# A change to a kernel

A Trainium2 kernel in raw Bass. Each change is traced through the code before it is run; then its result is given, and at the end why.

## The inputs

From the reference program:

~~~python
D_MODEL = 1024
BATCH = 1
SEQ = 512
DEPTH = 2
DEC_BATCH = 8
DEC_SEQ = 16
PAST_LEN = 256
CHUNK = 64
N_A = DEPTH // 2
N_B = DEPTH - N_A
HEAD_A = 64
H_A = D_MODEL // HEAD_A
LORA_DECAY = 64
LORA_AAA = 64
LORA_GATE = 128
HEAD_B = 64
H_B = D_MODEL // HEAD_B
D_B = H_B * HEAD_B
D_FF = -(-8 * D_MODEL // (3 * 256)) * 256
QBLK = 128
RMS_EPS = 1e-5
GN_EPS = 64e-5
SCALE = HEAD_B ** -0.5
F32 = jnp.float32
kernel_name = 'rwkv7_fox_yoco_stream_step'
_drawn_inputs = setup_inputs
def setup_inputs(seed: int = 0) -> dict:
    key = jax.random.key(seed)
    ks = iter(jax.random.split(key, 48))
    nrm = lambda shape, scale: scale * jax.random.normal(next(ks), shape, jnp.float32)
    uni = lambda shape, lo, hi: jax.random.uniform(next(ks), shape, jnp.float32, lo, hi)
    D = D_MODEL
    return {
        'x_prompt': nrm((BATCH, SEQ, D), 1.0),
        'x_sample': nrm((DEC_BATCH, DEC_SEQ, D), 1.0),
        'state_shift': nrm((N_A, DEC_BATCH, D), 1.0),
        'state_wkv': nrm((N_A, DEC_BATCH, H_A, HEAD_A, HEAD_A), 0.5),
        'cache_k': nrm((DEC_BATCH, PAST_LEN, H_B, HEAD_B), 1.0),
        'cache_v': nrm((DEC_BATCH, PAST_LEN, H_B, HEAD_B), 1.0),
        'cache_logf': jax.nn.log_sigmoid(uni((DEC_BATCH, PAST_LEN, H_B), 1.0, 4.0)),
        'ln1_g': 1.0 + nrm((DEPTH, D), 0.02),
        'ln2_g': 1.0 + nrm((DEPTH, D), 0.02),
        'w_gate': nrm((DEPTH, D, D_FF), D ** -0.5),
        'w_up': nrm((DEPTH, D, D_FF), D ** -0.5),
        'w_down': nrm((DEPTH, D_FF, D), D_FF ** -0.5),
        'mu': uni((N_A, 6, D), 0.0, 1.0),
        'w_r': nrm((N_A, D, D), D ** -0.5),
        'w_k': nrm((N_A, D, D), D ** -0.5),
        'w_v': nrm((N_A, D, D), D ** -0.5),
        'w_o': nrm((N_A, D, D), D ** -0.5),
        'w0': uni((N_A, D), -5.0, 1.0),
        'w1': nrm((N_A, D, LORA_DECAY), D ** -0.5),
        'w2': nrm((N_A, LORA_DECAY, D), 0.1 * LORA_DECAY ** -0.5),
        'a0': nrm((N_A, D), 0.5),
        'a1': nrm((N_A, D, LORA_AAA), D ** -0.5),
        'a2': nrm((N_A, LORA_AAA, D), 0.1 * LORA_AAA ** -0.5),
        'g1': nrm((N_A, D, LORA_GATE), D ** -0.5),
        'g2': nrm((N_A, LORA_GATE, D), LORA_GATE ** -0.5),
        'k_k': 0.85 + nrm((N_A, D), 0.02),
        'k_a': 1.0 + nrm((N_A, D), 0.02),
        'r_k': nrm((N_A, H_A, HEAD_A), 0.1),
        'lnx_g': 1.0 + nrm((N_A, D), 0.02),
        'lnx_b': nrm((N_A, D), 0.02),
        'kv_g': 1.0 + nrm((D,), 0.02),
        'w_kvf': nrm((D, 2 * D_B + H_B), D ** -0.5),
        'b_f': uni((H_B,), 1.0, 4.0),
        'w_q': nrm((N_B, D, D_B), D ** -0.5),
        'w_ob': nrm((N_B, D_B, D), D_B ** -0.5),
        'final_g': 1.0 + nrm((D,), 0.02),
    }
def setup_inputs(seed=0):
    import zlib
    import numpy as np
    out = dict(_drawn_inputs(seed))
    spreads = {}
    factors = {'ln2_g': 2.987,
     'w1': 8.0,
     'w2': 8.0,
     'k_k': 8.794,
     'k_a': 2.703,
     'lnx_g': 4.817,
     'lnx_b': 4.442,
     'kv_g': 2.771,
     'final_g': 8.655,
     'cache_k': 3.299,
     'cache_v': 2.954,
     'cache_logf': 8.0}
    for name, (base, spread) in spreads.items():
        noise = np.random.default_rng([zlib.crc32(name.encode()), seed]).standard_normal(out[name].shape)
        drawn = base * np.exp(spread * noise) if base else spread * noise
        out[name] = __import__('jax').numpy.asarray(drawn.astype(out[name].dtype))
    for name, factor in factors.items():
        out[name] = (out[name] * factor).astype(out[name].dtype)
    return out
~~~

## The kernel

This version passes the check below. Parts that the changes do not touch are left out, as marked.

~~~python
import numpy as np
D = 1024
P = 128
NF = D // P
TP = 512
NS = 8
TS = 16
T = TP + NS * TS
HALF = T // 2
NT = T // P
NPT = TP // P
HD = 64
NH = D // HD
PAST = 256
# ... lines 15 to 33 left out
def tables():
# ... lines 35 to 38 left out
    row, col = np.arange(P)[:, None], np.arange(P)[None, :]
# ... lines 40 to 47 left out
    half = np.arange(P // 2)[None, :]
# ... lines 49 to 67 left out
def chunk_stream():
# ... lines 69 to 72 left out
    def ffn(layer):
        out, at = [], 0
# ... lines 75 to 84 left out
def build(nc, src, dst):
# ... lines 86 to 88 left out
    MUL, ADD, SUB, MAX = ALU.mult, ALU.add, ALU.subtract, ALU.max
# ... lines 90 to 94 left out
        def __call__(self, name, shape, dt=F32, rows=P):
# ... lines 96 to 141 left out
    first = Space(work_at, rings_at)
# ... lines 143 to 197 left out
    key_t = Space(rkv_at, rkv_end)("key_t", [NF, T])
    query_t = Space(rkv_at + 4 * NF * T, rkv_end)("query_t", [NF, T])
# ... lines 200 to 202 left out
    o_tok = past("o_tok", [2, P])
# ... lines 204 to 218 left out
    row_sum = fox("row_sum", [4, 2])
    row_inv = fox("row_inv", [6, 2])
# ... lines 221 to 225 left out
    prob_t = ring5("prob_t", [2, 2, TP])
    prob3 = Space(low_wa_at, rkv_at)("prob3", [2, TP])
    probs = (prob0, prob1, prob2, prob3)
    decay_prompt = nc.dram_tensor("decay_prompt", (NH, TP), F32, kind="Internal").ap()
    decay_rows = nc.dram_tensor("decay_rows", (NH * TS, P), F32, kind="Internal").ap()
    ps = nc.alloc_psum_tensor("ps", [P, 8, 512], F32)
    def tab(name, rows=P):
# ... lines 233 to 239 left out
    ident = tab("ident")
    def pair_of(bank, rows=P, n=HALF):
# ... lines 242 to 245 left out
    def S(name):
        if name not in semaphores:
            semaphores[name] = nc.alloc_semaphore(name)
        return semaphores[name]
    bank_filled = [nc.alloc_semaphore(f"bank{b}_filled") for b in range(8)]
    bank_read = [nc.alloc_semaphore(f"bank{b}_read") for b in range(8)]
    uses, owner, place = [0] * 8, [None] * 8, {}
    def take(key, bank, width=1):
        waits = sorted({owner[b] for b in range(bank, bank + width) if owner[b] is not None})
        place[key] = (bank, uses[bank], waits)
        uses[bank] += 1
        for b in range(bank, bank + width):
            owner[b] = (bank, uses[bank])
    def claim(pe, key):
        for bank, n in place[key][2]:
            pe.wait_ge(bank_read[bank], n)
        return place[key][0]
    def fill(mm, key):
        mm.then_inc(bank_filled[place[key][0]], 1)
    def filled(eng, key):
        bank, n, _ = place[key]
        eng.wait_ge(bank_filled[bank], n + 1)
        return bank
    def read(ins, key):
        ins.then_inc(bank_read[place[key][0]], 1)
    def emptied(eng, key):
        bank, n, _ = place[key]
        eng.wait_ge(bank_read[bank], n + 1)
    def emptied_at(*key):
        bank, n, _ = place[key]
        return bank_read[bank], n + 1
    def filled_at(*key):
        bank, n, _ = place[key]
# ... lines 279 to 281 left out
    for n, (w, i, _) in enumerate(stream):
        first_of.setdefault(w, n)
    C_R, C_L, C_K, C_V, C_O = (first_of[w] for w in ("w_r", "w_lora", "w_k", "w_v", "w_o"))
# ... lines 285 to 287 left out
    def lin_plan(c, n=4):
        flipped = C_KV <= c < C_F
        for q in range(n):
            take(("lin", c, q), (c + flipped) % 2 * 4 + q)
    RING_SLOT, RING_BEFORE, RING_LOADS = {}, {}, {}
    newest, loads = [None, None], [0, 0]
    for c in range(len(stream)):
        if c != C_L:
            at = (c + (C_K <= c < C_O)) % 2
            loads[at] += 1
            RING_SLOT[c], RING_BEFORE[c], RING_LOADS[c] = at, newest[at], loads[at]
            newest[at] = c
# ... lines 300 to 310 left out
    def rms_plan(j, c):
        take(("rms", j), 2 if c % 2 and c != C_KV else 6, 2)
    def ffn_plan(l):
        for part, tiles in enumerate(FFT):
# ... lines 315 to 318 left out
            for mc in range(D // CW):
                for q in range(4):
                    take(("down", l, part, mc, q), (mc % 2) * 4 + q)
    take(("rms", 0), 6, 2)
    for c in range(C_R, C_L):
        if c - C_R >= 2:
            take(("low", c - C_R - 2), c % 2 * 4 + 2, 2)
        lin_plan(c)
    take(("low", 2), 2, 2)
    for c in range(C_K, C_V):
        lin_plan(c)
    for c in range(C_V, C_O):
        lin_plan(c, 3)
        if c == C_V:
            take(("zw", 0), 2, 2)
            take(("za", 0), 6, 2)
        if c == C_V + 1:
            take(("ss", 0), 6, 2)
# ... lines 337 to 340 left out
    for n in range(NPT):
        for j, step in enumerate(("pre", "u", "out")):
            STEPS[3 * (n + 1) + j].append((step, n))
    for k, step, hh in ((4, "s_from", 0), (6, "s_pre", 0), (7, "s_u", 0), (9, "s_out", 0), (14, "s_state", 0)):
        STEPS[k].append((step, hh))
# ... lines 346 to 351 left out
    def gram_plan(f, u):
        for hh in range(2):
            take(("gram", f, hh, u), 4 + hh)
    for u in range(NT):
        gram_plan(0, u)
    for i in range(NF + 1):
        for k in range(SLOTS if i < NF else LAST_SLOTS):
            if tile_of(i):
                phase, n = PHASES[k]
                for part in PARTS:
                    if phase == "add":
                        for hh in range(2):
                            take(("add", i, part, hh, n), 2 * part + hh)
                    else:
                        take((phase, i, part, n), 2 * part + (phase == "off"))
            if tile_of(i + 1) and k == 0:
                take(("zw", i + 1), 4, 2)
                take(("za", i + 1), 6, 2)
            if tile_of(i) and k == 1:
                take(("bk_tok", i, 0), 4)
                take(("bk_tok", i, 1), 5)
            if tile_of(i + 1) and k == 1:
                take(("ss", i + 1), 6, 2)
            if tile_of(i) and k == 2:
                take(("bk_tok", i, 2), 4)
            if tile_of(i - 1):
                for step, n in STEPS[k]:
                    if step == "out":
                        take(("y", i - 1, n), 5)
                        take(("state", i - 1, n), 6)
                    elif step in ("pre", "u"):
                        take((step, i - 1, n), 4)
                    elif step == "s_state":
                        for g, bank in enumerate((4, 7)):
                            take(("s_state", i - 1, g), bank)
                    else:
                        take((step, i - 1), 5 if step == "s_out" else 7)
            if tile_of(i) and k == 10:
                take(("bonus", i), 7)
            if tile_of(i + 1) and k >= FIRST_GRAM:
                gram_plan(i + 1, k - FIRST_GRAM)
            if i < NF and tile_of(i - 2) and k in OUTPUT_AT:
                take((OUTPUT_AT[k], i - 2), 6, 2)
            if i == NF and k in LAST_OUTPUT_AT:
                take(LAST_OUTPUT_AT[k], 0, 2)
            if i == NF and k in (3, 11):
                for q in range(2):
                    take(("lin", C_O, q if k == 3 else 2 + q), 2 + q if k == 3 else q)
    for q in range(4):
        if q == 2:
            take(("y_t", NF - 1), 6, 2)
        take(("lin", C_O + 1, q), 4 + q)
    for c in range(C_O + 2, C_O + 4):
        for q in range(4):
            take(("lin", c, q), (c + 1) % 2 * 4 + q)
    ffn_plan(0)
    for c in range(C_KV, C_KV + 4):
        lin_plan(c)
        if c == C_KV:
            rms_plan(2, C_KV)
    for c in range(C_KV + 4, C_KV + 8):
        lin_plan(c, 3)
# ... lines 414 to 425 stand in the diff
        kind, _, n = UNITS[i]
        return PAST + P if kind == "s" else (n + 1) * P
    def is_sample(i):
        return UNITS[i][0] == "s"
# ... lines 430 to 449 stand in the diff
    take(("rms", 4), 6, 2)
    USERS = ["r", "w", "a", "g", "k", "v", "o", "ffn0_raw", "ffn0", "kv_raw", "kv", "q", "ob", "ffn1_raw", "ffn1"]
    use = {n: i for i, n in enumerate(USERS)}
    def x_of(user):
        if user == "o":
            return x_hi, r_lo
        return (y_hi, y_lo) if user in ("w", "a", "g") else (x_hi, x_lo)
    class Chain:
        def __init__(self, eng, name):
            self.eng, self.sem, self.n = eng, S(name), 0
        def mark(self, ins):
            ins.then_inc(self.sem, 1)
# ... lines 462 to 464 left out
        def __call__(self, ins):
            self.mark(ins)
            self.wait()
    def made(c):
        return c + 1 if c < C_L else c
    def load_chunk(sp, c):
        w, i, n = stream[c]
        slot = RING_SLOT[c]
        if RING_BEFORE[c] is not None:
            sp.wait_ge(S("w_lo_made"), made(RING_BEFORE[c]))
        sp.dma_start(raw[:, slot, 0:n], src[w][i]).then_inc(S(f"raw{slot}_in"), 16)
    def load_lora(sp):
        w, i, _ = stream[C_L]
# ... lines 478 to 501 left out
    def make_hi(act, c):
# ... lines 503 to 505 left out
        if RING_BEFORE[c] is not None:
            wait_chunk_used(act, RING_BEFORE[c])
        act.activation(w_hi[:, slot, 0:n], raw[:, slot, 0:n], ACT.Copy).then_inc(S("w_hi_made"), 1)
    def make_lo(dve, c):
        n = stream[c][2]
        dve.wait_ge(S("w_hi_made"), made(c))
# ... lines 512 to 523 left out
    def make_lora_hi(act):
        act.wait_ge(S("lora_in"), 16)
        act.activation(lora_hi[:, :, :], lora_raw[:, :, :], ACT.Copy).then_inc(S("lora_hi_made"), 1)
# ... lines 527 to 535 left out
    def pe_features(pe, c, user):
        pe.wait_ge(S("w_lo_made"), made(c))
        if c in FIRST_CHUNKS or LAST_CHUNKS.get(user) == c:
# ... lines 539 to 542 left out
        for q in range(4):
# ... lines 544 to 548 left out
            fill(mm, ("lin", c, q))
    def pe_by_tiles(pe, c, user, k0, k1):
        last = LAST_CHUNKS.get(user) == c
        hi, lo = chunk_views(c)
        if k0 == 0:
            pe.wait_ge(S("w_lo_made"), made(c))
        for k in range(k0, k1):
            wait_split(pe, user, k)
            for q in range(4):
# ... lines 558 to 560 left out
                mm = three(pe, ps[:, place[("lin", c, q)][0], 0:HALF], hi[:, k, mt * P:(mt + 1) * P],
                           lo[:, k, mt * P:(mt + 1) * P], x_of(user)[0][:, k, t0:t0 + HALF], x_of(user)[1][:, k, t0:t0 + HALF],
                           k == 0, k == NF - 1)
                if k == NF - 1:
                    fill(mm, ("lin", c, q))
                elif last and q == 3:
                    mm.then_inc(S("tile_released"), 1)
    def pe_part(pe, c, user, ks, qs):
        hi, lo = chunk_views(c)
        xh, xl = x_of(user)
        for k in ks:
            if k == 0:
                pe.wait_ge(S("w_lo_made"), made(c))
# ... lines 574 to 582 left out
    def pe_tokens(pe, c, user):
        pe.wait_ge(S("w_lo_made"), made(c))
# ... lines 585 to 610 left out
    def pe_pair(pe, key, c, width, user, m0=0):
# ... lines 612 to 614 left out
        else:
            pe.wait_ge(S("w_lo_made"), made(c))
            hi, lo = chunk_views(c, NF, width)
        xh, xl = x_of(user)
        bank = claim(pe, key)
# ... lines 620 to 628 left out
    def act_x_hi(act, user, k, source, source_made, scale=1.0):
        act.wait_ge(*source_made)
        before = [u for u in USERS[:use[user]] if x_of(u)[0] is x_of(user)[0]]
# ... lines 632 to 635 left out
        act.activation(x_of(user)[0][:, k, :], source, ACT.Copy, scale=scale).then_inc(S("x_hi_made"), 1)
# ... lines 637 to 666 left out
    def act_root(act, j, chain, inv, tmp):
        emptied(act, ("rms", j))
        chain(act.activation(inv[:, :], tmp[:, :], ACT.Ln))
        act.activation(inv[:, :], inv[:, :], ACT.Exp, scale=-0.5).then_inc(S("root_made"), 1)
# ... lines 671 to 682 left out
        bank = claim(pe, ("rms", j))
# ... lines 684 to 687 left out
    def dve_square_sum(dve, j, k0, k1, sq, tmp):
        for k in range(max(1, k0), k1):
# ... lines 690 to 692 left out
            dve.tensor_tensor(tmp[:, :], sq[:, 0, :] if k == 1 else tmp[:, :], sq[:, k % 2, :], ADD).then_inc(S("summed"), 1)
    def dve_rms(dve, j, chain, inv, tmp, tmp2):
        bank = filled(dve, ("rms", j))
# ... lines 696 to 720 left out
    def pe_ffn(pe, l):
        for part, tiles in enumerate(FFT):
# ... lines 723 to 728 left out
            for mc in range(D // CW):
                for kc in range(2):
                    c = C_DN[l][part] + 2 * mc + kc
                    pe.wait_ge(S("w_lo_made"), made(c))
# ... lines 733 to 748 left out
    def act_ffn(act, l, chain):
        for part, tiles in enumerate(FFT):
            for pair in range(tiles // 2):
# ... lines 752 to 762 left out
                for q in range(5):
# ... lines 764 to 766 left out
                    if q < 4 and raw:
# ... lines 768 to 770 left out
                        act.activation(gate_e[:, q % 2, :], gate_t[:, q, :], ACT.Exp, scale=-1.0).then_inc(S("gate_exp"), 1)
# ... lines 772 to 869 left out
        bank = filled(dve, key)
# ... lines 871 to 877 left out
    def act_first(act, chain):
        act_rms(act, 0, chain, squares0, rms_inv0, rms_tmp0)
        act.wait_ge(S("shift_tab_in"), 16)
        act.activation(xn[:, :, NG - NS:, 0], shift_tab[:, :, :], ACT.Copy).then_inc(S("before_made"), 1)
# ... lines 882 to 888 left out
        act.activation(shift_out[:, :, :], xn[:, :, NG - NS - 1:, TS], ACT.Copy).then_inc(S("shift_out_made"), 1)
# ... lines 890 to 948 left out
        key = ("low", m)
        bank = filled(act, key)
# ... lines 951 to 963 left out
    def dve_first(dve, chain):
# ... lines 965 to 967 left out
        dve.tensor_scalar(one_minus_mu[:, :, :], vec[:, mu0:mu0 + 6, :], -1.0, 1.0, MUL, ADD).then_inc(S("one_minus_mu_made"), 1)
# ... lines 969 to 971 left out
        for k in range(NF + 2):
            if k < NF:
                dve.scalar_tensor_tensor(xn[:, k, :, 1:], by_streams(h[:, k, :]), col("ln1_0", k), by_streams(rms_inv0[:, :]), MUL, MUL)
                dve.scalar_tensor_tensor(xn[:, k, 1:NG - NS, 0], h[:, k, TS - 1:TP - 1:TS], col("ln1_0", k),
                                         rms_inv0[:, TS - 1:TP - 1:TS], MUL, MUL).then_inc(S("normed"), 1)
# ... lines 977 to 996 left out
        dve.reciprocal(low_g[:, :], low_g[:, :]).then_inc(S("low_g_made"), 1)
# ... lines 998 to 1000 left out
        for hh in range(2):
# ... lines 1002 to 1017 left out
    def dve_mix(dve, mi, k):
        e = NF * mi + k
        dve.wait_ge(S("kept"), e + 1)
        dve.scalar_tensor_tensor(by_streams(mix_at(e)), xn[:, k, :, 0:TS], col(f"mu{MIXES[mi][1]}", k), by_streams(mix_at(e)),
                                 MUL, ADD).then_inc(S("mixed"), 1)
# ... lines 1023 to 1028 left out
    def act_feature_groups(act, c, n, dst_t, scale=1.0):
# ... lines 1030 to 1060 left out
    def flat_pair(bank, n=T):
# ... lines 1062 to 1069 left out
    def score(f, hh, u, which):
# ... lines 1071 to 1112 left out
    def pe_filler(pe, bank, times=1):
        for _ in range(times):
# ... lines 1115 to 1121 left out
        for key, p0 in ((("zw", f), 0), (("za", f), 64)):
# ... lines 1123 to 1129 left out
        bank = claim(pe, ("ss", f))
# ... lines 1131 to 1133 left out
    def pe_grams(pe, f, u):
        if u == 0:
            for made in ("a_made", "b_made", "k_decayed"):
                pe.wait_ge(S(made), f + 1)
        pe.wait_ge(S("r_made"), 2 * f + (1 if u < NPT - 1 else 2))
        at = slice(u * P, (u + 1) * P)
# ... lines 1140 to 1143 left out
        for hh, bank in enumerate(banks):
            rows = slice(hh * HD, (hh + 1) * HD)
            pe.matmul(ps[:, bank, 0:P], ra[rows, f % 2, A_OF, at], bk[rows, 0, at], start=True, stop=True)
        for hh, bank in enumerate(banks):
            rows = slice(hh * HD, (hh + 1) * HD)
            pe.matmul(ps[:, bank, P:2 * P], bk[rows, 0, at], ra[rows, f % 2, R_OF, at], start=True, stop=True)
        for hh, bank in enumerate(banks):
# ... lines 1151 to 1154 left out
    def pe_key_tokens(pe, f, k):
        for j in ((0, 1) if k == 1 else (2,)):
            bank = claim(pe, ("bk_tok", f, j))
            for n in range(2 * j, min(2 * j + 2, NT)):
                for q in range(2):
                    at = (n % 2 * 2 + q) * P
# ... lines 1161 to 1164 left out
        bank = claim(pe, ("bonus", f))
# ... lines 1166 to 1382 left out
        bank = filled(act, ("bonus", f))
# ... lines 1384 to 1388 left out
        bank = filled(act, ("y_t", f))
# ... lines 1390 to 1394 left out
        for key, dst_t, n in ((("zw", f), sig_w, 0), (("za", f), gate_a, 1)):
            bank = filled(act, key)
            read(act.activation(halves(dst_t[:, :]), pair_of(bank), ACT.Exp, scale=-1.0, bias=neg_w0a0[:, n, f:f + 1]), key)
    def act_roots(act, f, done, chain):
# ... lines 1399 to 1405 left out
        if done is not None and tile_of(done):
            act.activation(stats[:, 1, :], stats[:, 1, :], ACT.Exp, scale=-0.5).then_inc(S("std_made"), 1)
        if tile_of(f):
            act.activation(tmp_q[:, :], tmp_q[:, :], ACT.Exp, scale=-0.5, bias=tab("log_shift")).then_inc(S("kk_root"), 1)
    def act_seeds(act, f):
        act.activation(inv_t[:, f % 2, :, :, 0:P:2].rearrange("p u h c -> p (u h) c"),
                       ident[:, 0:P:2].unsqueeze(1).broadcast_to([P, 2 * NT, HD]), ACT.Copy).then_inc(S("inv_seeded"), 1)
# ... lines 1413 to 1466 left out
    def act_prepare(act, f, k, chain):
        if k == 12:
# ... lines 1469 to 1473 left out
            act.activation(decays[:, f % 3, :], decays[:, f % 3, :], ACT.Exp, scale=-GAMMA).then_inc(S("decays_made"), 1)
# ... lines 1475 to 1512 left out
    def pool_prepare(pool, f, k, chain):
# ... lines 1514 to 1523 left out
        elif k == 13:
# ... lines 1525 to 1529 left out
            for n, at in ((NPT - 2, slice(0, TP - P)), (NPT - 1, slice(TP - P, T))):
                if f >= 2:
                    filled(pool, ("y", f - 2, n))
                pool.tensor_tensor(ra[:, f % 2, R_OF, at], r_t[:, f, at], c_mid[:, at], MUL).then_inc(S("r_made"), 1)
# ... lines 1534 to 1562 left out
    def dve_last_round(dve, chain):
# ... lines 1564 to 1600 left out
        bank = filled(dve, ("y_t", f))
# ... lines 1602 to 1604 left out
        dve.tensor_tensor(r_t[:, f, :], r_t[:, f, :], ra[:, 0, 1, :], ADD).then_inc(S("last_output_made"), 1)
        small(f)
    def dve_variance(dve, f):
        dve.wait_ge(S("y_squared"), f + 1)
        dve.tensor_reduce(stats[:, 1, :], r_t[:, f, :].rearrange("p (g i) -> p g i", i=HD), AX.X, ADD).then_inc(S("var_made"), 1)
# ... lines 1610 to 1620 left out
        bank = filled(dve, ("ss", f))
# ... lines 1622 to 1633 left out
        for hh in range(2):
# ... lines 1635 to 1639 left out
    def dve_prepare(dve, f, k, chain):
        part = T // 4
        if 6 <= k <= 9:
            x = sig_w[:, (k - 6) * part:(k - 5) * part]
            ins = dve.reciprocal(x, x)
# ... lines 1645 to 1655 left out
        elif k == 11:
            d = decays[:, f % 3, :]
            chain.wait()
            dve.tensor_tensor(d[:, 0:NPT - 1], c_mid[:, P - 1:TP - P:P], c_sum[:, P + HD - 1:TP:P], ADD)
            dve.tensor_copy(d[:, NPT - 1:NPT], c_mid[:, TP - 1:TP])
            chain(dve.tensor_copy(d[:, NPT:], c_mid[:, TP + TS - 1:T:TS]))
            dve.tensor_tensor(c_sum[:, :], c_mid[:, :], sig_w[:, :], SUB).then_inc(S("sums_made"), 1)
        elif 2 <= k <= 5:
            x = gate_a[:, (k - 2) * part:(k - 1) * part]
            ins = dve.reciprocal(x, x)
            if k == 5:
                ins.then_inc(S("gate_a_made"), 1)
# ... lines 1668 to 1673 left out
        elif k == 14:
            dve.wait_ge(S("kk_normed"), f + 1)
            if f >= 2:
                filled(dve, ("pre", f - 2, NPT - 1))
            dve.scalar_tensor_tensor(ra[:, f % 2, A_OF, :], kk[:, :], -1.0, c_sum[:, :], MUL, MUL).then_inc(S("a_made"), 1)
    def dve_merge(dve, f, k):
        phase, n = PHASES[k]
        m = LEVELS[n]
        for part in PARTS:
# ... lines 1683 to 1691 left out
            else:
                if n == 1:
                    dve.wait_ge(S("inv_seeded"), f + 1)
                for hh in range(2):
# ... lines 1696 to 1701 left out
                    else:
                        before = first_half(ident, m, True).unsqueeze(1).broadcast_to([P, u1 - u0, 64 // m, m])
                    read(dve.tensor_tensor(z, before, ps[:, bank, 0:(u1 - u0) * 64].rearrange("p (u b c) -> p u b c", u=u1 - u0, c=m),
                                           ADD), key)
    def dve_states(dve, f, k, chain):
        for step, n in STEPS[k]:
# ... lines 1708 to 1717 left out
            elif step == "out":
# ... lines 1719 to 1721 left out
                for hh in range(2):
                    rows = slice(hh * HD, (hh + 1) * HD)
                    ins = dve.scalar_tensor_tensor(state_p[rows, hh, :], ps[rows, bank, rows], decays[rows, f % 3, n:n + 1],
                                                   state_d[rows, hh, :], MUL, ADD)
                read(ins, ("state", f, n))
# ... lines 1727 to 1729 left out
            elif step == "s_state":
                for g in range(2):
                    bank = filled(dve, ("s_state", f, g))
                    half = state_s[:, g * NS // 2:(g + 1) * NS // 2, :]
                    read(dve.tensor_tensor(half, half, ps[:, bank, 0:HALF_STATES].rearrange("p (s i) -> p s i", s=NS // 2), ADD),
# ... lines 1735 to 1743 left out
    def dve_sums(dve, f, chain):
        for n in range(NPT):
            emptied(dve, ("y", f, n))
        emptied(dve, ("s_out", f))
        chain.mark(dve.tensor_reduce(stats[:, 0, :], k_t[:, f, :].rearrange("p (g i) -> p g i", i=HD), AX.X, ADD))
    def dve_centre(dve, f, chain):
        groups = k_t[:, f, :].rearrange("p (g i) -> p g i", i=HD)
        chain.wait()
        dve.scalar_tensor_tensor(groups, stats[:, 0, :].unsqueeze(2).broadcast_to([P, 2 * NT, HD]), -1.0 / HD, groups, MUL, ADD) \
# ... lines 1753 to 1764 left out
    def dve_output(dve, f, step):
        out_f = r_t[:, f, :]
        if step == 0:
            emptied(dve, ("y_t", f))
            bank = filled(dve, ("sv_t", f))
            read(dve.tensor_tensor(out_f, out_f, flat_pair(bank), ADD), ("sv_t", f))
        elif step == 1:
            emptied(dve, ("sv_t", f))
            bank = filled(dve, ("zg", f))
            read(dve.tensor_tensor(halves(out_f), halves(out_f), pair_of(bank), MUL), ("zg", f))
    def pe_fox(pe):
        pe_first_raw(pe, C_KV, "kv_raw", 2)
        for c in range(C_KV + 1, C_KV + 4):
            pe_features(pe, c, "kv_raw" if c == C_KV + 1 else "kv")
        for c in range(C_KV + 4, C_KV + 8):
            pe_tokens(pe, c, "kv")
# ... lines 1781 to 1799 stand in the diff
        if kind == "s":
            pe.wait_ge(S(f"past_k{a % 2}_in"), 16 * (a // 2 + 1))
            pe.wait_ge(S("q_stream_made"), a + 1)
            for keys, of in ((slice(0, PAST), past_k[:, a % 2, :, :]), (slice(PAST, PAST + P), key_t[:, :, TP:T])):
                for f4 in range(4):
# ... lines 1805 to 1814 stand in the diff
        pe.wait_ge(S("prob_made"), i + 1)
        bank = claim(pe, key)
        wide, keys = prob_banks(i)[1] == 2, unit_keys(i) // P
        for hh in range(1 if is_sample(i) else 2):
            for b in range(keys):
                at = ps[:, bank + hh, b * P:(b + 1) * P] if wide else ps[:, bank, (hh * keys + b) * P:(hh * keys + b + 1) * P]
                mm = pe.transpose(at, probs[i % 4][:, hh, b * P:(b + 1) * P], ident)
        fill(mm, key)
    def pe_out(pe, i):
        kind, a, n = UNITS[i]
        key = out_key(i)
        bank = claim(pe, key) if kind == "s" or n == NPT - 1 else place[key][0]
        emptied(pe, ("prob", i))
        if kind == "s":
            pe.wait_ge(S(f"past_v{a % 2}_in"), 16 * (a // 2 + 1))
            for b in range(3):
# ... lines 1831 to 1837 stand in the diff
                for hh in range(2):
                    out = ps[hh * HD:(hh + 1) * HD, bank, n * P:(n + 1) * P]
                    mm = pe.matmul(out, v_tok[:, b, a * P + hh * HD:a * P + (hh + 1) * HD], prob_t[:, i % 2, hh, b * P:(b + 1) * P],
                                   start=b == 0, stop=b == n)
        if kind == "s" or n == 0:
            fill(mm, key)
        else:
            mm.then_inc(S("pv_done"), 1)
    def out_done(i):
        kind, a, n = UNITS[i]
        if kind == "s" or n == 0:
            return filled_at(*out_key(i))
        return S("pv_done"), (NPT - 1) * a + NPT - n
    def act_fox(act, chain):
# ... lines 1852 to 1855 left out
        for c in range(C_KV + 2, C_KV + 4):
            make_hi(act, c + 1)
            act_feature_groups(act, c, c - C_KV, key_t)
        for c in range(C_KV + 4, C_KV + 8):
            make_hi(act, c + 1)
            act_token_groups(act, c, c - C_KV - 4)
        make_hi(act, C_Q)
        act_norm_split(act, "q")
        for c in range(C_Q, C_Q + 4):
            if c + 1 < C_OB:
                make_hi(act, c + 1)
            act_feature_groups(act, c, c - C_Q, query_t, -HD ** -0.5)
            if c == C_Q:
                act.wait_ge(S("f_abs_made"), 1)
# ... lines 1870 to 1915 stand in the diff
            emptied(act, ("o_t", LAST_SAMPLE))
            act_x_hi(act, "ob", f, query_t[:, f, :], emptied_at("out_p", f))
    def dve_fox(dve, chain):
        def scaled_keys(c):
            for q in range(4):
                bank = filled(dve, ("lin", c, q))
                t0 = q % 2 * HALF
                read(dve.tensor_tensor(key_t[:, 2 * (c - C_KV) + q // 2, t0:t0 + HALF], ps[:, bank, 0:HALF], rms_inv[:, t0:t0 + HALF], MUL),
                     ("lin", c, q))
        make_lo(dve, C_KV + 1)
# ... lines 1926 to 1933 left out
        bank = filled(dve, ("f",))
        read(dve.tensor_scalar(halves(logf[:, :]), pair_of(bank, 2 * NH), b_f[0:2 * NH, :], None, ADD), ("f",))
# ... lines 1936 to 1941 left out
        dve.tensor_scalar(log_u[:, :], log_e[:, :], 1.0, None, ADD).then_inc(S("f_u_made"), 1)
        dve.wait_ge(S("f_ln_made"), 1)
        chain(dve.tensor_scalar(log_u[:, :], log_u[:, :], -1.0, None, ADD))
        chain(dve.tensor_scalar(log_m[:, :], log_u[:, :], 0.0, None, ALU.is_equal))
        chain(dve.tensor_tensor(log_u[:, :], log_u[:, :], log_m[:, :], ADD))
        make_lo(dve, C_Q + 2)
        chain(dve.reciprocal(log_u[:, :], log_u[:, :]))
# ... lines 1949 to 1951 left out
        chain(dve.tensor_tensor(log_l[:, :], log_l[:, :], log_m[:, :], ADD))
        chain(dve.tensor_scalar(logf[:, :], logf[:, :], 0.0, None, ALU.min))
        dve.tensor_tensor(logf[:, :], logf[:, :], log_l[:, :], SUB).then_inc(S("logf_made"), 1)
        dve.wait_ge(S("logf_made"), 1)
        def one(n):
            return tab("ones", 2 * NH)[:, 0:1].broadcast_to([2 * NH, n])
        dve.tensor_tensor_scan(c_new[:, 0:TP], one(TP), logf[:, 0:TP], 0.0, MUL, ADD)
        dve.tensor_tensor_scan(c_new[:, TP:T], tab("keep", 2 * NH)[:, TP:T], logf[:, TP:T], 0.0, MUL, ADD).then_inc(S("decay_made"), 1)
        make_lo(dve, C_Q + 3)
        def scan_past(s, half):
# ... lines 1962 to 1972 stand in the diff
                if kind == "s":
# ... lines 1974 to 1996 stand in the diff
    def pool_fox(pool, chain):
        pool.wait_ge(S("logf_made"), 1)
        pool.memset(past_decay[:, :, 0:1], 0.0)
        pool.wait_ge(S("w_lo_made"), made(C_OB - 1))
        chain(pool.memset(q_stream[:, :, :, :], 0.0))
        def stream_queries(s):
            for pp in range(2):
                rows = slice(pp * HD, (pp + 1) * HD)
                ins = pool.tensor_copy(q_stream[rows, s, :, pp * TS:(pp + 1) * TS], query_t[rows, :, TP + s * TS:TP + (s + 1) * TS])
            ins.then_inc(S("q_stream_made"), 1)
            pool.wait_ge(S("q_stream_made"), s + 1)
        for i in range(NU):
            kind, a, n = UNITS[i]
            if kind == "s":
# ... lines 2011 to 2017 left out
                if a:
                    emptied(pool, ("score", unit["s", a - 1, n]))
                ins = pool.tensor_tensor(past_decay[:, n, PAST:], new_rows[:, n, :], s_mask[:, a, :], ADD)
            else:
                if n == NPT - 1:
                    pool.wait_ge(S(f"key_decay{a % 2}_in"), 16 * (a // 2 + 1))
                else:
                    emptied(pool, ("score", unit["p", a, n + 1]))
                last = key_decay[:, a % 2, :, n * P:(n + 1) * P]
                ins = pool.tensor_tensor(last, last, tab("causal").unsqueeze(1).broadcast_to([P, 2, P]), ADD)
            ins.then_inc(S("decay_masked"), 1)
            if kind == "s" and n == 1 and a + 1 < NS:
                pool.wait_ge(S("decay_masked"), i + 1)
                stream_queries(a + 1)
    def store_state_p(sp, f):
        for hh in range(2):
            rows = slice(hh * HD, (hh + 1) * HD)
            sp.dma_start(dst["state_p"][f, rows, :], state_p[rows, hh, :]).then_inc(S("state_p_stored"), 16)
    block = nc.Block()
    with block:
        @block.sync
        def _(sp):
# ... lines 2040 to 2064 left out
            for f in range(NF):
# ... lines 2066 to 2069 left out
                if f:
                    emptied(sp, ("state", f - 1, NPT - 1))
# ... lines 2072 to 2091 left out
            emptied(sp, ("state", NF - 1, NPT - 1))
# ... lines 2093 to 2097 left out
            for c in range(C_O + 2, C_OB):
                load_chunk(sp, c)
                if c == C_Q:
# ... lines 2101 to 2103 left out
                    sp.dma_start(dst["k"], key_t[:, :, :]).then_inc(S("kv_stored"), 16)
# ... lines 2105 to 2109 left out
            sp.dma_start(decay_prompt, c_new[0:NH, 0:TP]).then_inc(S("decay_prompt_stored"), 16)
            sp.dma_start(decay_rows.rearrange("(h q) n -> h q n", q=TS), c_new[0:NH, TP:T].unsqueeze(1).broadcast_to([NH, TS, P])) \
# ... lines 2112 to 2114 left out
            def load_key_decay(g):
                sp.dma_start(key_decay[:, g % 2, :, :], decay_prompt[2 * g:2 * g + 2, :].unsqueeze(0).broadcast_to([P, 2, TP])) \
                  .then_inc(S(f"key_decay{g % 2}_in"), 16)
            def load_past(s):
                if s >= 2:
                    filled(sp, ("score", unit["s", s - 2, 1]))
# ... lines 2121 to 2129 left out
                if s >= 2:
                    sp.wait_ge(*out_done(unit["s", s - 2, 1]))
# ... lines 2132 to 2153 left out
        def _(pool):
# ... lines 2155 to 2161 left out
        def _(act):
# ... lines 2163 to 2181 left out
        def _(pe):
# ... lines 2183 to 2197 left out
        def _(dve):
# ... lines 2199 to 2296 left out
    for name, shape in OUTPUTS.items():
# ... lines 2298 to 2301 left out
~~~

## The check

Each version is built for the chip and then run in the instruction-level simulator with its race detector on. The run must end, and the outputs must be finite and agree with the reference within bounds. A version can fail by a data race, a semaphore race, a deadlock, NaN or inf, wrong values, a read of memory that it has not written, or a refusal by the build. The simulator fills memory that was never written with NaN and refuses most reads of bytes that still belong to an earlier tile.

## Change 1, to the kernel above

~~~diff
--- before.py
+++ after.py
@@ -414,12 +414,14 @@
     take(("f",), 6, 2)
     for c in range(C_Q, C_Q + 4):
         lin_plan(c)
-    KINDS = {0: "ppspsp", NF - 1: "spsppp"}
-    UNITS = []
+    TURN_KINDS = [(("p", 3),), (("p", 2),), (("s", 0), ("s", 1)), (("p", 1), ("p", 0))]
+    LAST_KINDS = [TURN_KINDS[2], TURN_KINDS[0], TURN_KINDS[1], TURN_KINDS[3]]
+    UNITS, TURNS = [], []
     for g in range(NF):
-        left = {"p": iter(range(NPT - 1, -1, -1)), "s": iter(range(2))}
-        UNITS += [(kind, g, next(left[kind])) for kind in KINDS.get(g, "pspspp")]
-    NU = len(UNITS)
+        for kinds in LAST_KINDS if g == NF - 1 else TURN_KINDS:
+            TURNS.append(range(len(UNITS), len(UNITS) + len(kinds)))
+            UNITS += [(kind, g, n) for kind, n in kinds]
+    NU, NTURNS = len(UNITS), len(TURNS)
     unit = {u: i for i, u in enumerate(UNITS)}
     LAST_SAMPLE = unit["s", NS - 1, 1]
     def unit_keys(i):
@@ -430,20 +432,41 @@
     def out_key(i):
         kind, a, n = UNITS[i]
         return ("out_s", a, n) if kind == "s" else ("out_p", a)
-    def o_t_at(i):
-        return i - 6 if 6 <= i < NU + 6 and is_sample(i - 6) else None
+    def turn(j):
+        return TURNS[j] if 0 <= j < NTURNS else ()
+    def score_col(i):
+        kind, _, n = UNITS[i]
+        return 2 * P if kind == "p" and n == 0 else 0
+    def o_t_of(j):
+        return [i for i in turn(j) if is_sample(i)]
+    def take_beside(key, first):
+        bank = place[first][0]
+        place[key] = (bank, uses[bank], [])
+        uses[bank] += 1
+        for b in range(8):
+            if owner[b] == (bank, uses[bank] - 1):
+                owner[b] = (bank, uses[bank])
     def prob_banks(i):
         kind, _, n = UNITS[i]
-        return (4, 2) if kind == "p" and n >= 2 else (5 if kind == "p" and n == 1 else 4, 1)
-    for i in range(NU + 6):
-        if i < NU:
-            take(("score", i), i % 2 * 2, 1 if is_sample(i) else 2)
-        if 3 <= i < NU + 3:
-            take(("prob", i - 3), *prob_banks(i - 3))
-        if 4 <= i < NU + 4 and out_key(i - 4) not in place:
-            take(out_key(i - 4), 7 if is_sample(i - 4) else 6)
-        if o_t_at(i) is not None:
-            take(("o_t", o_t_at(i)), 3)
+        return (4, 2) if kind == "p" and n >= 2 else (4 + n, 1)
+    for j in range(NTURNS + 5):
+        for i in turn(j):
+            if score_col(i):
+                take_beside(("score", i), ("score", i - 1))
+            else:
+                take(("score", i), j % 2 * 2 + (UNITS[i][2] if is_sample(i) else 0), 1 if is_sample(i) else 2)
+        for i in turn(j - 3):
+            if is_sample(i) and UNITS[i][2]:
+                take_beside(out_key(i), out_key(i - 1))
+            elif out_key(i) not in place:
+                take(out_key(i), 7 if is_sample(i) else 6)
+        for i in turn(j - 2):
+            take(("prob", i), *prob_banks(i))
+        for i in o_t_of(j - 4):
+            if UNITS[i][2]:
+                take_beside(("o_t", i), ("o_t", i - 1))
+            else:
+                take(("o_t", i), 7)
     for c in range(C_OB, C_OB + 4):
         lin_plan(c)
     ffn_plan(1)
@@ -1781,19 +1804,18 @@
         pe_pair(pe, ("f",), C_F, P, "kv")
         for c in range(C_Q, C_Q + 4):
             pe_features(pe, c, "q")
-        for i in range(NU + 6):
-            if i < NU:
+        for j in range(NTURNS + 5):
+            for i in turn(j):
                 pe_scores(pe, i)
-            if 3 <= i < NU + 3:
-                pe_prob_t(pe, i - 3)
-            if 4 <= i < NU + 4:
-                pe_out(pe, i - 4)
-            j = o_t_at(i)
-            if j is not None:
-                key = ("o_t", j)
-                emptied(pe, out_key(j))
+            for i in turn(j - 3):
+                pe_out(pe, i)
+            for i in turn(j - 2):
+                pe_prob_t(pe, i)
+            for i in o_t_of(j - 4):
+                key, n = ("o_t", i), UNITS[i][2]
+                emptied(pe, out_key(i))
                 bank = claim(pe, key)
-                fill(pe.transpose(ps[:, bank, 0:P], o_tok[:, UNITS[j][2], :], ident), key)
+                fill(pe.transpose(ps[:, bank, (2 + n) * P:(3 + n) * P], o_tok[:, n, :], ident), key)
     def pe_scores(pe, i):
         kind, a, n = UNITS[i]
         bank = claim(pe, ("score", i))
@@ -1805,10 +1827,11 @@
                     f = 4 * n + f4
                     mm = pe.matmul(ps[32 * f4:32 * f4 + 32, bank, keys], q_stream[:, a, f, :], of[:, f, :], start=True, stop=True)
         else:
+            at = slice(score_col(i), score_col(i) + (n + 1) * P)
             keys = (n + 1) * P
             for hh in range(2):
                 rows = slice(hh * HD, (hh + 1) * HD)
-                mm = pe.matmul(ps[:, bank + hh, 0:keys], query_t[rows, a, n * P:(n + 1) * P], key_t[rows, a, 0:keys], start=True, stop=True)
+                mm = pe.matmul(ps[:, bank + hh, at], query_t[rows, a, n * P:(n + 1) * P], key_t[rows, a, 0:keys], start=True, stop=True)
         fill(mm, ("score", i))
     def pe_prob_t(pe, i):
         key = ("prob", i)
@@ -1831,7 +1854,7 @@
                 for f4 in range(4):
                     f = 4 * n + f4
                     v = past_v[:, a % 2, b, f * P:(f + 1) * P] if b < 2 else v_tok[:, SAMPLE, f * P:(f + 1) * P]
-                    mm = pe.matmul(ps[32 * f4:32 * f4 + 32, bank, 0:P], prob_t[:, i % 2, 0, b * P + 32 * f4:b * P + 32 * f4 + 32], v,
+                    mm = pe.matmul(ps[32 * f4:32 * f4 + 32, bank, n * P:(n + 1) * P], prob_t[:, i % 2, 0, b * P + 32 * f4:b * P + 32 * f4 + 32], v,
                                    start=b == 0, stop=b == 2)
         else:
             for b in range(n + 1):
@@ -1870,46 +1893,47 @@
                 act.activation(log_e[:, :], log_e[:, :], ACT.Exp, scale=-1.0).then_inc(S("f_exp_made"), 1)
                 act.wait_ge(S("f_u_made"), 1)
                 act.activation(log_l[:, :], log_u[:, :], ACT.Ln).then_inc(S("f_ln_made"), 1)
-        for i in range(NU + 6):
-            if 3 <= i < NU + 3:
-                j = i - 3
-                n, key = unit_keys(j), ("prob", j)
+        for j in range(NTURNS + 5):
+            for i in turn(j - 3):
+                kind, a, n = UNITS[i]
+                if kind == "s":
+                    key = out_key(i)
+                    bank = filled(act, key)
+                    if n == 0:
+                        filled(act, out_key(i + 1))
+                    act.wait_ge(S("prob_made"), i + 1)
+                    read(act.activation(o_tok[:, n, :], ps[:, bank, n * P:(n + 1) * P], ACT.Copy, scale=row_inv[:, i % 6, 0:1]), key)
+                elif n == 0:
+                    key = out_key(i)
+                    bank = filled(act, key)
+                    read(act.activation(query_t[:, a, 0:TP], ps[:, bank, :], ACT.Copy), key)
+            for i in turn(j - 2):
+                n, key = unit_keys(i), ("prob", i)
                 bank = filled(act, key)
-                if j >= 2:
-                    act.wait_ge(*out_done(j - 2))
-                heads = 1 if is_sample(j) else 2
-                made = ps[:, bank:bank + heads, 0:n] if prob_banks(j)[1] == 2 else \
+                if i >= 2:
+                    act.wait_ge(*out_done(i - 2))
+                heads = 1 if is_sample(i) else 2
+                made = ps[:, bank:bank + heads, 0:n] if prob_banks(i)[1] == 2 else \
                     ps[:, bank, 0:heads * n].rearrange("p (h n) -> p h n", h=heads)
-                read(act.activation(prob_t[:, j % 2, 0:heads, 0:n], made, ACT.Copy), key)
-            if i < NU:
+                read(act.activation(prob_t[:, i % 2, 0:heads, 0:n], made, ACT.Copy), key)
+            for i in turn(j):
                 n = unit_keys(i)
                 emptied(act, ("score", i))
                 for hh in range(1 if is_sample(i) else 2):
                     ins = act.activation(probs[i % 4][:, hh, 0:n], probs[i % 4][:, hh, 0:n], ACT.Exp, scale=-1.0,
                                          bias=low[:, i % 4, hh:hh + 1], accum_out=row_sum[:, i % 4, hh:hh + 1])
                 ins.then_inc(S("exp_made"), 1)
-            if i == 14:
+            if j == 9:
                 make_hi(act, C_OB)
-            j = i - 4
-            if 0 <= j < NU:
-                kind, a, n = UNITS[j]
-                if kind == "s":
-                    key = out_key(j)
-                    bank = filled(act, key)
-                    act.wait_ge(S("prob_made"), j + 1)
-                    read(act.activation(o_tok[:, n, :], ps[:, bank, 0:P], ACT.Copy, scale=row_inv[:, j % 6, 0:1]), key)
-                elif n == 0:
-                    key = out_key(j)
-                    bank = filled(act, key)
-                    read(act.activation(query_t[:, a, 0:TP], ps[:, bank, :], ACT.Copy), key)
-            j = o_t_at(i)
-            if j is not None:
-                _, s, half = UNITS[j]
-                key = ("o_t", j)
+            for i in o_t_of(j - 4):
+                _, s, half = UNITS[i]
+                key = ("o_t", i)
                 bank = filled(act, key)
+                if half == 0:
+                    filled(act, ("o_t", i + 1))
                 for pp in range(2):
                     rows = slice(pp * HD, (pp + 1) * HD)
-                    v = ps[rows, bank, 0:P].rearrange("p (f c) -> p f c", f=4)[:, :, pp * TS:(pp + 1) * TS]
+                    v = ps[rows, bank, (2 + half) * P:(3 + half) * P].rearrange("p (f c) -> p f c", f=4)[:, :, pp * TS:(pp + 1) * TS]
                     ins = act.activation(query_t[rows, 4 * half:4 * half + 4, TP + s * TS:TP + (s + 1) * TS], v, ACT.Copy)
                 read(ins, key)
         for f in range(NF):
@@ -1962,11 +1986,13 @@
             dve.wait_ge(S(f"past_log{s % 2}_in"), 16 * (s // 2 + 1))
             dve.tensor_tensor_scan(past_decay[:, half, 1:PAST], tab("ones")[:, 0:1].broadcast_to([P, PAST - 1]),
                                    past_log[:, s % 2, half, 0:PAST - 1], 0.0, MUL, SUB).then_inc(S("past_scanned"), 1)
-        for i in range(NU + 1):
-            if i < NU:
+        for j in range(NTURNS + 1):
+            for i in turn(j):
                 kind, a, n = UNITS[i]
-                key, keys = ("score", i), unit_keys(i)
+                key, keys, at = ("score", i), unit_keys(i), score_col(i)
                 bank = filled(dve, key)
+                if kind == "p" and n == 1:
+                    filled(dve, ("score", i + 1))
                 if i >= 4:
                     filled(dve, ("prob", i - 4))
                 dve.wait_ge(S("decay_masked"), i + 1)
@@ -1974,23 +2000,23 @@
                     dve.wait_ge(S("past_scanned"), 2 * a + n + 1)
                 for hh in range(1 if kind == "s" else 2):
                     decay = past_decay[:, n, :] if kind == "s" else key_decay[:, a % 2, hh, 0:keys]
-                    ins = dve.tensor_tensor_reduce(probs[i % 4][:, hh, 0:keys], ps[:, bank + hh, 0:keys], decay, 1.0, 3e38, ADD, ALU.min,
+                    ins = dve.tensor_tensor_reduce(probs[i % 4][:, hh, 0:keys], ps[:, bank + hh, at:at + keys], decay, 1.0, 3e38, ADD, ALU.min,
                                                    accum_out=low[:, i % 4, hh:hh + 1])
                 read(ins, key)
-            j = i - 1
-            if j >= 0:
-                keys = unit_keys(j)
-                heads = 1 if is_sample(j) else 2
-                dve.wait_ge(S("exp_made"), j + 1)
-                ins = dve.reciprocal(row_inv[:, j % 6, 0:heads], row_sum[:, j % 4, 0:heads])
-                if not is_sample(j):
+            for i in turn(j - 1):
+                keys = unit_keys(i)
+                heads = 1 if is_sample(i) else 2
+                dve.wait_ge(S("exp_made"), i + 1)
+                ins = dve.reciprocal(row_inv[:, i % 6, 0:heads], row_sum[:, i % 4, 0:heads])
+                if not is_sample(i):
                     chain(ins)
                     for hh in range(2):
-                        ins = dve.tensor_scalar(probs[j % 4][:, hh, 0:keys], probs[j % 4][:, hh, 0:keys], row_inv[:, j % 6, hh:hh + 1], None, MUL)
+                        ins = dve.tensor_scalar(probs[i % 4][:, hh, 0:keys], probs[i % 4][:, hh, 0:keys], row_inv[:, i % 6, hh:hh + 1], None, MUL)
                 ins.then_inc(S("prob_made"), 1)
-            if i + 1 < NU and is_sample(i + 1):
-                scan_past(*UNITS[i + 1][1:])
-            if i == 16:
+            for i in turn(j + 1):
+                if is_sample(i):
+                    scan_past(*UNITS[i][1:])
+            if j == 11:
                 make_lo(dve, C_OB)
         for f in range(NF):
             dve_x_lo(dve, "ob", f, query_t[:, f, :])
~~~

### Trace

1. The diff, hunk by hunk.
- Plan: `TURN_KINDS`/`LAST_KINDS` build `UNITS` and `TURNS`. `take_beside` adds a bank use with no wait list. `score_col` puts p0 at columns 256:384. `out_s` and `o_t` both go to bank 7.
- `pe_fox`: per turn j it runs scores j, out j-3, prob_t j-2, o_t j-4.
- `pe_scores`, `pe_out`: column slices.
- `act_fox`: out copies j-3, prob copies j-2, exps j, o_t copies j-4; `make_hi` moves to j==9.
- `dve_fox`: scores j, inverses j-1, scans j+1; `make_lo` moves to j==11.

2. Units by hand. For g=0..6 the turns are 4g: p3, 4g+1: p2, 4g+2: s0,s1, 4g+3: p1,p0. Units 6g..6g+5 are p3,p2,s0,s1,p1,p0. For g=7, turn 28 is units 42,43 (s0,s1), turn 29 is 44 (p3), 30 is 45 (p2), 31 is 46,47 (p1,p0). NU=48, NTURNS=32. `range(NTURNS + 5)` reaches j=36, past the last out (34) and last o_t (turn 28, j=32). `turn()` returns `()` outside the range.

3. Does `take_beside` keep the counts right? If bank 2 has u uses after p1, p0 gets `(2, u, [])`, uses become u+1, and both owners equal to `(2, u)` (banks 2 and 3) become `(2, u+1)`. The next width-2 take of bank 2 therefore waits for p0's read. A bank-3 owner is covered too. Each bank's fills come from PE, and in this section its reads come from one engine, in plan order.

4. Score banks. p3 takes 0,1; p2 takes 2,3; s0 takes 0; s1 takes 1; p1/p0 share 2,3. s1 in bank 1 inherits owner (0, p3), and the next p3 waits on owners of both 0 and 1. Could PE write p0 while DVE reads p1 in the same bank and quadrant? The Trainium skill's PSUM page says that is a collision. DVE has `if kind == "p" and n == 1: filled(dve, ("score", i + 1))` before its first read. p0's `start=True` clears bits of the bank, not data, and p1 is a finished single matmul, so its values survive.

5. Columns. p1 writes 0:256, p0 writes 256:384, p3 0:512. DVE reads `ps[:, bank + hh, at:at + keys]` with the same `score_col`. All lie within a 512-word bank.

6. Prob banks. s0 uses 4, s1 5, p1 5 (2*256=512 words), p0 4 (256 words). Neighbours p2 and p3 take (4,2), so single-bank takes inherit the pair's owner and the next pair waits on both. ACT reading bank 4 while PE writes bank 5 is not a collision.

7. Bank 7. The sequence is out s0 (0:128), out s1 (128:256), o_t s0 (256:384), o_t s1 (384:512). ACT at half 0 waits for both outs, so PE is finished there before any read. `take(("o_t", i), 7)` captures the owner left by s1's out, so PE's claim waits for s1's read; o_t s1 adds `emptied(pe, out_key(i))`. ACT waits for both transposes before copying. The next s0 claim waits for the o_t s1 read. Accumulation in s1 clears the quadrant's bits only after s0's group has finished.

8. `o_tok`. ACT writes it, PE reads it after `emptied(out_key)`, and the next stream's ACT write comes after ACT itself waited for both o_t fills. Even between g=6 (o_t at j=30) and g=7 (out at j=31) that order holds.

9. `prob_t[i % 2]`: ACT waits `out_done(i - 2)`. Unit 2 copies at j=4 and needs unit 0, out at PE j=3. Unit 3 needs unit 1, PE j=4, issued before prob_t. Unit 5 (j=5) needs unit 3, PE j=5, also before prob_t. Unit 6 (j=6) needs unit 4, whose pv count is 4-1=3, PE j=6. Unit 44 (j=31) needs unit 42, PE j=31; unit 47 (j=33) needs unit 45, PE j=33. PE's out needs only prob copies from ACT j-1. No cycle.

10. `probs[i % 4]`: DVE waits for `filled(prob, i-4)`. Unit 5 (turn 3) needs prob 1, PE j=3, after PE's scores of turn 3, and that needs `prob_made` 2 from DVE j=2. Unit 6 (turn 4) needs prob 2, PE j=4, needing DVE j=3. Unit 42 needs prob 38, PE j=28, needing DVE j=27. Unit 44 needs prob 40, PE j=29, needing DVE j=28. Each waits backwards only.

11. `low` and `row_sum` have four slots. The closest turns for units i and i+4 are two apart (1 and 5, 2 and 6, 40 and 44). DVE's inverse of i runs a turn after i, before its score of i+4, and ACT's exp of i+4 waits for that score. Closed.

12. `row_inv[i % 6]`: the tight case is unit 38 (s0 of g=6, turn 26) against unit 44 (turn 29). ACT reads slot 2 in its out copy at j=29. DVE overwrites it after `exp_made` 45, from ACT's exp at j=29, issued after the out copy. The skill's PSUM page calls ScalarE's queue strict FIFO, so the read is ahead. Placing out copies before exps is what makes this hold.

13. ACT at j waits for out j-3 and prob j-2 before exps j. DVE at j+1 waits for exps j. PE at j produces out j-3 from ACT j-1 copies, and prob j-2 from DVE j-1. Scores j need only DVE j-2's reads. DVE's p1 wait on p0 is met by PE's next group, and Pool's p0 mask waits for p1's read, which DVE issues first. No cycle.

14. Pool runs `UNITS` in order and `decay_masked` counts match i+1. Its prompt masks still wait for score n+1, and sample masks for stream a-1. Scans for s0,s1 occur at DVE 4g+1 (27 for g=7) in order, giving `past_scanned` = 2a+n+1.

15. Is `make_hi` at j==9 reachable? SP's order of loads (`# ... lines 2132 to 2153 left out`) is unseen. Old i=14 was p2 of g=2; new j=9 also ends with p2 of g=2 (unit 13). By then out s1 of g=1 (turn 6) is done, so the visible `out_done` wait of `load_past(3)` is met. DVE j=11 likewise ends g=2, near old i=16. Call-site waits for key_decay reuse are also unseen; waits keyed by `unit[...]` would follow the new order.

16. Tail. `emptied(act, ("o_t", LAST_SAMPLE))` names unit 43, still placed, the last o_t read. `out_p` still fills on n==0, after p3..p1 in every group.

17. Nothing found breaks an ordering. The riskiest access is unit 44's overwrite of `row_inv` against unit 38's read, closed by the ACT out copy preceding the exp whose `exp_made` DVE awaits. Shared bank 7 is next, closed by the double `filled` waits and the owner captured for o_t. What remains open is the unseen SP order. The forecast is a pass.

Verdict before the run: it passes the check (chance of passing: 82 in 100).

### Result

The version passed the check. It also gave the right result on a Trainium2 chip.

## Why change 1 passed

A near version failed with a data race:

~~~text
PsumBankConflict: PSUM bank conflict (core 0): DVE READ(ps) and the earlier PE WRITE(ps) both use PSUM bank 2, partitions 0-31, and nothing orders them: the earlier instruction is PE instruction #8711 and engine DVE is only synchronized with PE instructions through #8710.
Prior Instruction I-15439 :  PE Matmult out=[dt.float32@ps_set+1280:[[4096, 128], [1, 128]]] in=[dt.float32@key_t_122_set:[[5120, 64], [1, 128]], dt.float32@query_t_123_set:[[5120, 64], [1, 128]]] start_tensor_calc=True stop_tensor_calc=True tile_size=(64, 128) tile_position=(0, 0) 
[cut]
~~~

From that version to this one:

~~~diff
--- before.py
+++ after.py
@@ -1900,4 +1900,6 @@
                     key = out_key(i)
                     bank = filled(act, key)
+                    if n == 0:
+                        filled(act, out_key(i + 1))
                     act.wait_ge(S("prob_made"), i + 1)
                     read(act.activation(o_tok[:, n, :], ps[:, bank, n * P:(n + 1) * P], ACT.Copy, scale=row_inv[:, i % 6, 0:1]), key)
@@ -1928,4 +1930,6 @@
                 key = ("o_t", i)
                 bank = filled(act, key)
+                if half == 0:
+                    filled(act, ("o_t", i + 1))
                 for pp in range(2):
                     rows = slice(pp * HD, (pp + 1) * HD)
@@ -1988,4 +1992,6 @@
                 key, keys, at = ("score", i), unit_keys(i), score_col(i)
                 bank = filled(dve, key)
+                if kind == "p" and n == 1:
+                    filled(dve, ("score", i + 1))
                 if i >= 4:
                     filled(dve, ("prob", i - 4))
~~~

The easiest place to break is the bank shared by scores p1 and p0. `take_beside` gives p0 an empty wait list, so PE writes p0 at columns 256:384 without waiting for DVE to read p1 at 0:256. The columns are disjoint, but the message treats the whole bank and quadrant as one resource.

The protection is `if kind == "p" and n == 1:` followed by `filled(dve, ("score", i + 1))`. Before reading p1, DVE waits for p0's last matmul, and PE cannot write either bank again until p0 is read. The wait cannot close a cycle there: p0's claim waits for nothing.

The near version lacks these lines. Its message names the pair: a DVE read and PE write #8711 at `ps_set+1280`, width 128. Since 1280 = 2*512 + 256, that is bank 2, column 256: p0's first head. DVE was synchronized only through #8710, likely p1's last matmul.

The rule comes from the message and from the Trainium skill's PSUM page, which says two engines on one bank and quadrant at once collide even at disjoint columns. That page measures such collisions on trn2, so the guard matters beyond the checker. No chip run of the near version is shown; this one gave the right result on a chip.

The trace in hindsight. Step 4 decided it: it asked about p0's write beside p1's read and closed it with the line the near version lacks.

False words in step 4: "p3 takes 0,1; p2 takes 2,3". For g=7, p3 is turn 29 and takes 2,3; p2 is turn 30 and takes 0,1. So g=7's s0 and s1 follow g=6's s0 and s1 in banks 0 and 1, not p3, and p2 comes after them. The banks are still ordered, since each of these claims waits for the last owner's read.

Step 6's "single-bank takes inherit the pair's owner" is too broad: in g=0..6, p1 and p0 follow s1 and s0 in banks 5 and 4, not a pair.

False words in step 13: "Scores j need only DVE j-2's reads". Sample scores also wait for `past_k` and `q_stream_made`. Likewise in step 9, "PE's out needs only prob copies from ACT j-1": sample outs also wait for `past_v`, and claims wait for bank reads. No cycle follows.

Step 14's "prompt masks still wait for score n+1" does not hold for p3, whose mask waits for the `key_decay` load.

Step 15 rested on SP's left-out load order; the pass settles that doubt for this run.

To carry over. When two matmul results are placed in disjoint columns of one PSUM bank and the second is written without waiting for the first to be read, check that the reader waits for the second fill before its first read.
